# A change to a kernel

A Trainium2 kernel in raw Bass. Each change is traced through the code before it is run; then its result is given, and at the end why.

## The inputs

From the reference program:

~~~python
D_MODEL = 1024
BATCH = 1
SEQ = 256
DEPTH = 2
HEAD_DIM = 64
SB_HEADS = (3 * D_MODEL) // (8 * HEAD_DIM)
FOX_HEADS = (3 * D_MODEL) // (8 * HEAD_DIM)
SB_DIM = SB_HEADS * HEAD_DIM
FOX_DIM = FOX_HEADS * HEAD_DIM
POOL_WINDOWS = (2, 4, 8, 16)
POOL_DIM = D_MODEL // 4
POOL_GROUP = POOL_DIM // len(POOL_WINDOWS)
MIX_DIM = SB_DIM + FOX_DIM + POOL_DIM
SPLIT_POINTS = [SB_DIM, 2 * SB_DIM, 3 * SB_DIM,
                3 * SB_DIM + FOX_DIM, 3 * SB_DIM + 2 * FOX_DIM, 3 * SB_DIM + 3 * FOX_DIM,
                3 * SB_DIM + 3 * FOX_DIM + FOX_HEADS]
C_IN = 3 * SB_DIM + 3 * FOX_DIM + FOX_HEADS + POOL_DIM
Q_BLOCK = 128
MEM_LEN = 256
XA_HEADS = 4
XA_HEAD_DIM = D_MODEL // XA_HEADS
D_FF = ((8 * D_MODEL // 3 + 255) // 256) * 256
N_EXPERTS = 8
TOP_K = 2
MOE_BLOCK = 256
N_DENSE = (DEPTH + 1) // 2
N_MOE = DEPTH // 2
EPS = 1e-6
kernel_name = 'hymba_sb_fox_pool_moe_trunk'
_drawn_inputs = setup_inputs
def setup_inputs(seed: int = 0) -> dict:
    key = jax.random.key(seed)
    ks = jax.random.split(key, 26)
    f32 = jnp.float32
    def nrm(k, shape, fan_in):
        return jax.random.normal(k, shape, f32) * (fan_in ** -0.5)
    def gain(k, shape):
        return 1.0 + 0.05 * jax.random.normal(k, shape, f32)
    return {
        'x': jax.random.normal(ks[0], (BATCH, SEQ, D_MODEL), f32),
        'mem': jax.random.normal(ks[1], (BATCH, MEM_LEN, D_MODEL), f32),
        'mix_norm_pre': gain(ks[2], (DEPTH, D_MODEL)),
        'mix_norm_post': gain(ks[3], (DEPTH, D_MODEL)),
        'w_in': nrm(ks[4], (DEPTH, D_MODEL, C_IN), D_MODEL),
        'b_forget': 2.0 + 0.5 * jax.random.normal(ks[5], (DEPTH, FOX_HEADS), f32),
        'pool_w': nrm(ks[6], (DEPTH, len(POOL_WINDOWS), POOL_GROUP, POOL_GROUP), POOL_GROUP),
        'pool_scale': 1.0 + 0.1 * jax.random.normal(ks[7], (DEPTH, POOL_DIM), f32),
        'w_out': nrm(ks[8], (DEPTH, MIX_DIM, D_MODEL), MIX_DIM),
        'xa_norm_pre': gain(ks[9], (DEPTH, D_MODEL)),
        'xa_norm_post': gain(ks[10], (DEPTH, D_MODEL)),
        'mem_norm': gain(ks[11], (DEPTH, D_MODEL)),
        'xa_wq': nrm(ks[12], (DEPTH, D_MODEL, D_MODEL), D_MODEL),
        'xa_wkv': nrm(ks[13], (DEPTH, D_MODEL, 2 * D_MODEL), D_MODEL),
        'xa_wo': nrm(ks[14], (DEPTH, D_MODEL, D_MODEL), D_MODEL),
        'ffn_norm_pre': gain(ks[15], (DEPTH, D_MODEL)),
        'ffn_norm_post': gain(ks[16], (DEPTH, D_MODEL)),
        'dense_w_gate': nrm(ks[17], (N_DENSE, D_MODEL, D_FF), D_MODEL),
        'dense_w_up': nrm(ks[18], (N_DENSE, D_MODEL, D_FF), D_MODEL),
        'dense_w_down': nrm(ks[19], (N_DENSE, D_FF, D_MODEL), D_FF),
        'router_w': nrm(ks[20], (N_MOE, D_MODEL, N_EXPERTS), D_MODEL),
        'moe_w_gate': nrm(ks[21], (N_MOE, N_EXPERTS, D_MODEL, D_FF), D_MODEL),
        'moe_w_up': nrm(ks[22], (N_MOE, N_EXPERTS, D_MODEL, D_FF), D_MODEL),
        'moe_w_down': nrm(ks[23], (N_MOE, N_EXPERTS, D_FF, D_MODEL), D_FF),
    }
def setup_inputs(seed=0):
    import zlib
    import numpy as np
    out = dict(_drawn_inputs(seed))
    spreads = {}
    factors = {}
    for name, (base, spread) in spreads.items():
        noise = np.random.default_rng([zlib.crc32(name.encode()), seed]).standard_normal(out[name].shape)
        drawn = base * np.exp(spread * noise) if base else spread * noise
        out[name] = __import__('jax').numpy.asarray(drawn.astype(out[name].dtype))
    for name, factor in factors.items():
        out[name] = (out[name] * factor).astype(out[name].dtype)
    return out
~~~

## The kernel

This version passes the check below. Parts that the changes do not touch are left out, as marked.

~~~python
from contextlib import ExitStack, nullcontext
import numpy as np
import concourse.bass as bass
from concourse import mybir
ALU = mybir.AluOpType
ACT = mybir.ActivationFunctionType
AX_X = mybir.AxisListType.X
F32 = mybir.dt.float32
F32R = mybir.dt.float32r
I32 = mybir.dt.int32
U32 = mybir.dt.uint32
P = 128
D = 1024
SEQ = 256
DEPTH = 2
# ... lines 16 to 44 left out
QUARTER = P // 4
# ... lines 46 to 49 left out
GROUPS = 4
# ... lines 51 to 56 left out
MOST = {0: QUARTER, 1: HALF_BLOCK, 2: P, **WIDE_SLOTS}
# ... lines 58 to 83 left out
C_IDENT, C_EPS, C_FIRST = 0, 128, 132
# ... lines 85 to 92 left out
def of_step(s):
    return 2 if s < WIDE_STEPS - 1 else 1
def in_stream():
    order = []
    for u, (_, start, stop) in enumerate(UNITS):
        for s in range(start, stop):
            for kind in ("gate", "up"):
                order += [(u, kind, s, i) for i in range(of_step(s))]
            if s > start:
                order += [(u, "down", s - 1, i) for i in range(of_step(s - 1))]
        order += [(u, "down", stop - 1, i) for i in range(of_step(stop - 1))]
# ... lines 104 to 108 left out
def piece(u, kind, s, i=0):
    return PLACE_OF[u, kind, s, i]
def is_last(u, s):
    return s == UNITS[u][2] - 1
ROWS_AT = {WIDE_STEPS: {(1, "up"): 0, (2, "up"): 1, (3, "up"): 2, (4, "up"): 3, (5, "up"): "spread"},
           WIDE_STEPS // 2: {(0, "up"): 0, (1, "up"): 1, (1, "out"): 2, (2, "up"): 3, (2, "mid"): "spread"}}
def rows_at(u, s, where):
    _, start, stop = UNITS[u]
    what = ROWS_AT[stop - start].get((s - start, where))
    return None if u + 1 == COUNT_UNITS and what != "spread" else what
def lay_out(given):
# ... lines 120 to 133 left out
        at = slice(n * FFC, (n + 1) * FFC)
# ... lines 135 to 137 left out
    for u, (e, start, stop) in enumerate(UNITS):
        for s in range(start, stop):
            n = of_step(s)
            at = slice(s * WIDE, s * WIDE + n * FFC)
            for i in range(n):
                rows = slice(i * (D // n), (i + 1) * (D // n))
                for kind, name in (("gate", "moe_w_gate"), ("up", "moe_w_up")):
                    put(piece(u, kind, s, i), given[name][0, e][rows, at])
                first = s * WIDE + i * FFC
                put(piece(u, "down", s, i), given["moe_w_down"][0, e][first:first + FFC])
# ... lines 148 to 153 left out
def constants():
# ... lines 155 to 161 left out
    for b in (0, SEQ):
        c[:, C_STRICT + b:C_STRICT + b + P] = i < j
        c[:, C_MIN + b:C_MIN + b + P] = np.where(i < j, 0.0, LOW)
        c[:, C_CAUSAL + b:C_CAUSAL + b + P] = np.where(j <= i, 0.0, LOW)
# ... lines 166 to 171 left out
def build(nc, a, out, consts_dram):
    with ExitStack() as ctx:
        def sb(name, shape, dt=F32):
            return ctx.enter_context(nc.sbuf_tensor(name, shape, dt))
        def sem(name):
            return ctx.enter_context(nc.semaphore(name))
        banks = ctx.enter_context(nc.psum_tensor("banks", [P, BANKS, HALF], F32))
# ... lines 179 to 204 left out
        with ExitStack() as as_parts:
            turned_parts = as_parts.enter_context(nc.sbuf_tensor("turned_parts", [P, 2, GROUPS, P], F32R))
# ... lines 207 to 222 left out
        ident = cst[:, C_IDENT:C_IDENT + P]
# ... lines 224 to 269 left out
        place_g = view(after_heads, 3072, TT, SEQ)
# ... lines 271 to 347 left out
        mixed = sem("mixed")
# ... lines 349 to 351 left out
        hidden_turned = sem("hidden_turned")
        hT_half, hT_ready = sem("hT_half"), sem("hT_ready")
        gpre_in, router_ready = sem("gpre_in"), sem("router_ready")
        row_gained, row_high, row_low = sem("row_gained"), sem("row_high"), sem("row_low")
        x_by_dve = sem("x_by_dve")
        rest_silu, rest_hidden, rest_turned, rest_ready = (
            sem(f"rest_{n}") for n in ("silu", "hidden", "turned", "ready"))
        rest_done, half_done = sem("rest_done"), sem("half_done")
# ... lines 360 to 365 stand in the diff
        chosen_ready = sem("chosen_ready")
        rank_full, rank_ready = sem("rank_full"), sem("rank_ready")
        place_ready, place_g_ready = sem("place_ready"), sem("place_g_ready")
        gathered, x_ready = sem("gathered"), sem("x_ready")
        spread_full, spread_ready = sem("spread_full"), sem("spread_ready")
        sum_full, sum_added = sem("sum_full"), sem("sum_added")
# ... lines 372 to 406 left out
        def split_tile(layer, stage, i):
# ... lines 408 to 412 left out
            for j in range(2):
                d = 2 * i + j
                g = GAIN_OF[stage] + KT * layer + d
                high, low = (mix_high, mix_low) if stage == "xaT" else (x_high, x_low)
                parts.append((high[:, d, :], src[:, j * SEQ:(j + 1) * SEQ], gcols[:, g:g + 1], low[:, d, :]))
# ... lines 418 to 442 left out
        def width(s):
            return of_step(s) * FFC
        def blocks_per_step(s):
            return width(s) // P
        def wait_mixed(eng, c):
            eng.wait_ge(mixed, MIXER + (c - c_moe + 1))
        def step_at(e, s):
            return STEPS + step_of(e, s)
        def step_of(e, s):
            return STEPS_BEFORE[e] + s - UNITS[e][1]
        def blocks_of(groups):
            return 1 if groups < 3 else 2
        def turned_of(s):
            return view(banks[:, 7, :], 0, GROUPS, P)[:, 0:2 * of_step(s), :]
        def turned_wide(s):
            both = banks[:, 4:6, :].rearrange("p a b -> p (a b)")
            return view(both, 0, GROUPS, SEQ)[:, 0:2 * of_step(s), :]
        def halves_at(e, s):
            at = 2 if is_last(e, s) else 0
            return range(at, at + of_step(s))
# ... lines 463 to 468 left out
        def experts(eng, name, do):
            for e in range(COUNT_UNITS):
# ... lines 471 to 475 left out
                if here == 0:
                    eng.br_cond(tokens < QUARTER + 1, f"{name}_class0_{e}", f"{name}_over0_{e}")
# ... lines 478 to 485 left out
        def other_classes(eng, name, do):
            for e in range(COUNT_UNITS):
                tokens, here, before = counts[name][e], STRAIGHT.get(e, 1), chosen_in[name][e]
                def choose(label, classes):
# ... lines 490 to 495 left out
                    choose(f"of{rest}", classes[1:])
# ... lines 497 to 515 left out
        def halves_of_output(dst, blocks):
            if blocks == 1:
# ... lines 518 to 533 left out
        def halves(e, kind, s):
            return [(piece(e, kind, s, i), half) for i in range(of_step(s)) for half in range(2)]
# ... lines 536 to 613 left out
        def _(pool):
# ... lines 615 to 630 left out
            for layer in range(DEPTH):
# ... lines 632 to 635 left out
                for h in range(HEADS):
                    at = decay_rows(h, 32)
                    chain(pool.tensor_scalar(fox_q[at, h, :], ones[at, :], ident[at, at.start + h:at.start + h + 1], None,
# ... lines 639 to 661 left out
            last = DEPTH - 1
            pool.wait_ge(xa_mix, XH * DEPTH)
            pool.dma_start(gpre, a["ffn_norm_pre"][last:last + 1, :].to_broadcast([P, D])).then_inc(gpre_in, 16)
            def gated_places(e):
                n = UNITS[e][0]
                pool.wait_ge(spread_full, e)
                for t in range(TT):
                    g = gate[:, t, n:n + 1]
                    for slots in (slice(0, QUARTER), slice(P, SEQ)):
                        pool.tensor_scalar(place_g[:, t, slots], iota[:, slots], rank[:, t, n:n + 1], g, ALU.is_equal, ALU.mult)
                    for i, again in enumerate(rank_again):
                        slots = slice((i + 1) * QUARTER, (i + 2) * QUARTER)
                        ins = pool.tensor_scalar(place_g[:, t, slots], iota[:, slots], again[:, t, n:n + 1], g,
# ... lines 675 to 688 left out
        def _(act):
# ... lines 690 to 694 left out
            def move(out_, in_, scale=1.0):
                return act.activation(out_, in_, ACT.Copy, scale=scale)
# ... lines 697 to 710 left out
            def rms_part(n, t, block, blocks, src):
                width = D // blocks
# ... lines 713 to 718 left out
                if block < blocks - 1:
# ... lines 720 to 812 left out
            def take_hidden(c, r, n, first=False, last=False):
                act.wait_ge(hidden_ready, n + 1)
                if last:
# ... lines 816 to 823 left out
            def step(layer, c, r, n, ahead=(0, 1, 2), last=False):
# ... lines 825 to 829 left out
                if last:
                    take_hidden(c, r, n, last=True)
                split_next(1)
                if not last:
# ... lines 834 to 845 left out
            def dense(layer, c):
# ... lines 847 to 851 left out
                step(layer, c + MIXER - 4, 0, STEPS - 1, last=True)
                act.preload_act_table_set("natural_log_exp_and_others")
                square_output(layer, c + MIXER - 1)
            def take_rows(e, pair, bank):
                act.wait_ge(gathered, ROW_PAIRS * e + pair + 1)
                both = token_rows[:, e % 2, 2 * pair:2 * pair + 2, :].rearrange("p a b -> p (a b)")
                move(both, banks[:, bank, :]).then_inc(x_ready, 1)
            def expert(e, groups):
                blocks, bank = blocks_of(groups), rows_bank(groups)
                def take_silu(s):
                    wait_mixed(act, piece(e, "gate", s, of_step(s) - 1))
                    if groups == 0:
                        used = slice(0, QUARTER * blocks_per_step(s))
                        ins = act.activation(inner[s % 2][used, 0:P], banks[used, 4, 0:P], ACT.Silu)
                    elif groups == 1:
                        ins = act.activation(inner[s % 2][:, 0:width(s) // 2], banks[:, 4, 0:width(s) // 2], ACT.Silu)
                    elif groups < GROUPS:
                        ins = act.activation(inner[s % 2][:, 0:width(s)], banks[:, 4, 0:width(s)], ACT.Silu)
# ... lines 870 to 885 stand in the diff
                    wait_mixed(act, piece(e, "down", last, of_step(last) - 1))
                    move(*halves_of_output(y_sb, blocks)[0]).then_inc(y_first, 1)
                def take_rest(s):
                    act.wait_ge(rest_done, piece(e, "up", s, of_step(s) - 1) - c_moe + 1)
                    used = slice(0, QUARTER * blocks_per_step(s))
                    act.activation(inner_rest[s % 2][used, :], banks[used, 6, 0:P], ACT.Silu).then_inc(rest_silu, 1)
# ... lines 892 to 894 left out
                            wait_mixed(act, c - 2)
                        else:
                            act.wait_ge(half_done, c - 2 - c_moe + 1)
                    if half == 0:
                        wait_loaded(act, c)
                    move(high_half(c, half), raw_half(c, half)).then_inc(half_high, 1)
# ... lines 901 to 906 stand in the diff
                        act.wait_ge(x_ready, len(FIRST_BY_ACT))
                    else:
                        act.wait_ge(x_ready, ROW_PAIRS * (e + 1))
                    move(rows_high[:, :, :], token_rows[:, e % 2, :, 0:P]).then_inc(rows_high_ready, 1)
                    for c, half in halves(e, "gate", start):
                        make_high(c, half)
                    for s in range(start, stop):
                        ups = halves(e, "up", s)
                        downs = halves(e, "down", s - 1) if s > start else []
# ... lines 916 to 919 left out
                        if s > start:
                            take_turned(s - 1)
                        make_high(*ups[-1])
                        for c, half in downs[:-1]:
                            make_high(c, half)
                        next_rows(s, "up")
                        if s > start:
                            make_high(*downs[-1])
                        if s < last:
# ... lines 929 to 939 stand in the diff
                if groups == 3:
                    return split_expert()
                act.nop().then_inc(rest_silu, stop - start)
# ... lines 943 to 948 stand in the diff
                        next_rows(s, where)
                take_output()
            act.preload_act_table_set("natural_log_exp_and_others")
            act.dma_start(gcols[:, :], a["gains"]).then_inc(vectors_in, 16)
            for layer in range(DEPTH):
                pre(layer, 0)
                if layer == 0:
                    split(0, 0)
                    act.wait_ge(vectors_in, 16)
                    act.nop().then_inc(tile_act, 1)
# ... lines 959 to 1032 left out
        def _(dve):
# ... lines 1034 to 1051 left out
            def move(out_, in_, scale=1.0):
                return dve.tensor_scalar(out_, in_, scale, None, ALU.mult)
            def low(out_, in_, high, gain=None):
                if gain is None:
                    return dve.tensor_tensor(out_, in_, plain(high), ALU.subtract)
                return dve.scalar_tensor_tensor(out=out_, in0=in_, scalar=gain, in1=plain(high), op0=ALU.mult,
                                                op1=ALU.subtract)
            def split(layer, c, r=0):
                dve.wait_ge(high_ready, r * RAW + (c + 1))
                low(low_at(c), raw_at(c), high_at(c)).then_inc(low_ready, 1)
            def take(layer, stage, i):
                n = tile(layer, stage, i)
                if splits(layer, stage):
                    dve.wait_ge(tile_high, highs_before(n) + 1)
                    for high, src, gain, dst in split_tile(layer, stage, i):
                        ins = low(dst, src, high, gain)
# ... lines 1068 to 1097 left out
            def decay(layer):
# ... lines 1099 to 1106 left out
                for h in range(HEADS):
                    dve.tensor_scalar(fox_q[decay_rows(h, 0), h, :], fc, ident[0:HEADS, h:h + 1], None, ALU.mult)
# ... lines 1109 to 1131 left out
            def heads(layer):
                for i in range(1, HEADS + 2):
# ... lines 1134 to 1142 left out
                    if i >= 2 and i % 2 == 1:
                        pair = (i - 3) // 2
                        dve.wait_ge(sb_high, PAIRS * layer + pair + 1)
                        low(mix_low[:, pair, :], head_bank(layer, 7)[:, 0:SEQ], mix_high[:, pair, :]).then_inc(sb_mix, 1)
                        dve.wait_ge(fox_high, PAIRS * layer + pair + 1)
                        low(mix_low[:, PAIRS + pair, :], head_bank(layer, 6)[:, 0:SEQ],
# ... lines 1149 to 1162 left out
            def xa_heads(layer):
                for i in range(2, XH + 2):
# ... lines 1165 to 1169 left out
                    low(mix_low[:, both, :].rearrange("p a b -> p (a b)"), cross_bank(layer, 4 + j % 2),
# ... lines 1171 to 1178 left out
            def take_hidden(n, last=False):
                dve.wait_ge(hT_half, n + 1)
                high, dst = hT_last if last else (hT_high, hT_low)
                low(dst, hidden, high).then_inc(hT_ready, 1)
            def step(layer, c, r, n, ahead=(0, 1, 2), last=False):
# ... lines 1184 to 1186 left out
                if not isinstance(n, int) or n:
                    dve.wait_ge(hT_ready, n)
# ... lines 1189 to 1192 left out
                if last:
                    take_hidden(n, True)
                split_next(1)
                if not last:
# ... lines 1197 to 1218 left out
            def dense(layer, c):
# ... lines 1220 to 1224 left out
                step(layer, c + MIXER - 4, 0, STEPS - 1, last=True)
# ... lines 1226 to 1234 left out
            def expert(e, groups):
                blocks = blocks_of(groups)
                def multiply(s):
                    dve.wait_ge(silu_ready, step_at(e, s) + 1)
                    wait_mixed(dve, piece(e, "up", s, of_step(s) - 1))
                    if groups == 0:
                        used = slice(0, QUARTER * blocks_per_step(s))
# ... lines 1242 to 1249 left out
                def take_turned(s):
                    dve.wait_ge(hidden_turned, step_at(e, s) + 1)
                    if groups == 0:
                        ins = move(turned[:, halves_at(e, s)[0], 0:QUARTER * blocks_per_step(s)],
                                   banks[:, 7, 0:QUARTER * blocks_per_step(s)])
                    elif groups == 1:
                        parts = halves_at(e, s)
                        ins = move(turned[:, parts[0]:parts[-1] + 1, 0:P], turned_of(s)[:, 0:len(parts), :])
                    elif groups == 2:
                        ins = move(turned[:, 0:2 * of_step(s), columns_at(e, s)], turned_of(s))
                    elif groups == 3:
                        dve.wait_ge(turned_high, step_of(e, s) + 1)
                        some = slice(0, blocks_per_step(s))
                        ins = low(turned_parts[:, 1, some, :], turned_of(s), turned_parts[:, 0, some, :])
                    else:
                        ins = move(turned[:, 0:2 * of_step(s), :], turned_wide(s))
                    ins.then_inc(hT_ready, 1)
                start, stop = UNITS[e][1:]
                last = stop - 1
                def take_output():
                    wait_mixed(dve, piece(e, "down", last, of_step(last) - 1))
                    move(*halves_of_output(y_sb, blocks)[1]).then_inc(y_second, 1)
                def add_shares(which):
# ... lines 1273 to 1278 stand in the diff
                    rest = inner_rest[s % 2][used, :]
                    dve.tensor_tensor(rest, rest, banks[used, 6, P:2 * P], ALU.mult).then_inc(rest_hidden, 1)
                def take_rest(s):
                    dve.wait_ge(rest_turned, step_of(e, s) + 1)
                    used = slice(0, QUARTER * blocks_per_step(s))
                    move(turned_rest[:, used], banks[:, 6, 2 * P:3 * P][:, used]).then_inc(rest_ready, 1)
                def make_low(c, half):
# ... lines 1286 to 1288 left out
                    low(low_half(c, half), raw_half(c, half), high_half(c, half)).then_inc(half_low, 1)
                def split_expert():
                    dve.wait_ge(rows_high_ready, e + 1)
                    low(rows_low[:, e % 2, :, 0:P], token_rows[:, e % 2, :, 0:P], rows_high[:, :, :]).then_inc(rows_low_ready, 1)
                    for c, half in halves(e, "gate", start):
                        make_low(c, half)
                    for s in range(start, stop):
                        ups = halves(e, "up", s)
                        downs = halves(e, "down", s - 1) if s > start else []
# ... lines 1298 to 1300 left out
                        if s > start:
                            take_turned(s - 1)
# ... lines 1303 to 1307 left out
                            make_low(c, half)
                        multiply(s)
                        if s > start:
                            make_low(*downs[-1])
                        else:
                            add_shares((2, 3))
# ... lines 1314 to 1323 stand in the diff
                if groups == 3:
                    return split_expert()
                dve.nop().then_inc(rest_hidden, stop - start)
# ... lines 1327 to 1332 stand in the diff
                    if s == start:
                        add_shares((0, 1))
                    multiply(s)
                    if s == start:
                        add_shares((2, 3))
                    if groups == GROUPS:
                        take_turned(s)
                if groups < GROUPS:
                    take_turned(last)
                take_output()
            def route_rows():
# ... lines 1344 to 1347 left out
                for t in range(TT):
                    dve.wait_ge(row_high, t + 1)
                    low(xn_low[:, t, :], xn[:, t, :], xn_high[:, t, :]).then_inc(row_low, 1)
                move(strict_one, strict[:, 0:P])
                chain(move(every_one, ones[:, 0:P]))
            def route():
# ... lines 1354 to 1386 left out
                dve.tensor_scalar(up_to_quarter, counted, QUARTER + 0.5, None, ALU.is_lt)
                chain(dve.tensor_scalar(up_to_half, counted, HALF_BLOCK + 0.5, None, ALU.is_lt))
                for t in range(TT):
                    for again, fits, shift in ((rank_again[0], up_to_quarter, QUARTER), (rank_again[1], up_to_half, HALF_BLOCK)):
# ... lines 1391 to 1393 left out
                for t in range(TT):
                    ins = dve.scalar_tensor_tensor(out=rank_again[2][:, t, :], in0=up_to_quarter, scalar=float(QUARTER),
# ... lines 1396 to 1401 left out
            for layer in range(DEPTH):
# ... lines 1403 to 1410 left out
                low(f_low, w_forget[:, layer, :, :], f_high).then_inc(forget_low, 1)
# ... lines 1412 to 1479 left out
        def _(pe):
            def bank(n):
# ... lines 1482 to 1497 left out
            def keep_busy(dst, times):
                for _ in range(times):
                    pe.transpose(dst[:, 0:P], ident, ident)
            def turn_stage(layer, stage, src, ready, count):
                for t in range(TT):
                    pe.wait_ge(ready, count - TT + t + 1)
                    for i in range(COUNT[stage]):
                        n = tile(layer, stage, i)
                        dst = banks[:, n % BANKS, :] if t else bank(n)
                        for j in range(2):
                            ins = pe.transpose(dst[:, j * SEQ + t * P:j * SEQ + (t + 1) * P],
                                               src[:, t, (2 * i + j) * P:(2 * i + j + 1) * P], ident)
                        if t == TT - 1:
                            ins.then_inc(tile_full, 1)
            def pieces(layer, stage, tokens=None, x=x_parts, turned=None, of=None):
                for i in range(COUNT[stage]) if of is None else of:
# ... lines 1514 to 1523 left out
                    dst = bank(n)[:, 0:FFC]
# ... lines 1525 to 1553 left out
            def heads(layer):
                for i in range(1, HEADS + 2):
                    if 2 <= i < HEADS:
                        head_front(layer, i)
                    if i <= HEADS:
# ... lines 1559 to 1569 left out
                        for m in range(3):
                            ins = pe.transpose(head_bank(layer, 5)[:, m * P:(m + 1) * P],
                                               fox_p[:, j % 2, m * P:(m + 1) * P], ident)
# ... lines 1573 to 1575 left out
                    if i >= 2:
                        j, n = i - 2, HEADS * layer + i - 2
                        out_rows, pairs = own_rows(j), PAIRS * layer + j // 2
                        for kind, b, wt, ready, moved, done in ((0, 7, sb_w, sb_wt, sb_mix, sb_out),
                                                                (1, 6, fox_pT, fox_pt, fox_mix, fox_out)):
                            pe.wait_ge(ready, n + 1)
# ... lines 1582 to 1598 left out
            def xa_heads(layer):
                for i in range(1, XH + 2):
# ... lines 1601 to 1604 left out
                    if i <= XH:
# ... lines 1606 to 1609 left out
                        for m in range(TT):
                            for t in range(TT):
                                ins = pe.transpose(cross_bank(layer, 2 + j % 2)[:, m * SEQ + t * P:m * SEQ + (t + 1) * P],
                                                   x_p[:, j % 2, t * SEQ + m * P:t * SEQ + (m + 1) * P], ident)
# ... lines 1614 to 1645 left out
            def down(c, at, n, begin=False, halves=False):
                wait_parts(c)
                pe.wait_ge(hT_ready, n + 1)
# ... lines 1649 to 1659 left out
            def step(c, at, n, begin=False):
                gate_or_up(c, at, 0, before=n)
                gate_or_up(c + 1, (at + 1) % SPLIT, 1, before=n)
                down(c + 2, (at + 2) % SPLIT, n - 1, begin)
            def gather(e, pair, bank):
                pe.wait_ge(place_ready, TT * (e + 1))
                for d in (2 * pair, 2 * pair + 1):
                    for h, part in enumerate((xn_high, xn_low)):
                        for t in range(TT):
                            ins = pe.matmul(banks[:, bank, d % 2 * SEQ:(d % 2 + 1) * SEQ], part[:, t, d * P:(d + 1) * P],
# ... lines 1670 to 1672 left out
            def share(e, halves):
                pe.wait_ge(spread_ready, e + 1)
                pe.wait_ge(y_first, e + 1)
                pe.wait_ge(y_second, e + 1)
                def add(blocks):
                    for i in halves:
                        t, hh = i // 2, i % 2
                        for m in range(blocks):
                            ins = pe.matmul(banks[:, i, :], spread[:, m, t * P:(t + 1) * P],
                                            y_sb[:, m, hh * HALF:(hh + 1) * HALF], start=(m == 0), stop=(m == blocks - 1))
# ... lines 1683 to 1687 left out
            def expert(e, groups):
                blocks, bank = blocks_of(groups), rows_bank(groups)
                x = token_rows[:, e % 2, :, :]
                start, stop = UNITS[e][1:]
                last = stop - 1
                rows_pending = [None]
                def wait_first_rows(i):
                    pe.wait_ge(x_ready, i + 1)
                    pe.wait_ge(x_by_dve, i + 1)
                    if i:
                        pe.nop().then_inc(x_ready, len(FIRST_BY_DVE))
                def plain_product(dst, stay, move, start, stop):
                    return pe.matmul(dst, stay, move, start=start, stop=stop, skip_group_check=True)
                def columns(half, s):
                    kind, dst = ("gate", "up")[half], banks[:, 4 + half, :]
                    per, w = KT // of_step(s), width(s)
                    for i in range(of_step(s)):
                        c = piece(e, kind, s, i)
# ... lines 1706 to 1709 left out
                        for k in range(per):
                            first, last = i == 0 and k == 0, i == of_step(s) - 1 and k == per - 1
                            if groups == 0:
                                for q in range(blocks_per_step(s)):
                                    ins = plain_product(dst[q * QUARTER:(q + 1) * QUARTER, 0:P], x[:, i * per + k, 0:QUARTER],
                                                        wt[:, k, q * P:(q + 1) * P], first, last)
                            elif groups == 1:
                                for h in range(2):
                                    own = slice(h * HALF_BLOCK, (h + 1) * HALF_BLOCK)
                                    ins = plain_product(dst[own, 0:w // 2], x[:, i * per + k, 0:HALF_BLOCK],
                                                        wt[:, k, h * (w // 2):(h + 1) * (w // 2)], first, last)
                            elif groups == 2:
                                ins = plain_product(dst[:, 0:w], x[:, i * per + k, 0:P], wt[:, k, :], first, last)
                            else:
                                for b in range(blocks):
                                    ins = plain_product(banks[:, 4 + 2 * half + b, 0:w], x[:, i * per + k, b * P:(b + 1) * P],
                                                        wt[:, k, :], first, last)
                        ins.then_inc(mixed, 1)
                def rest_columns(half, s):
                    kind, per = ("gate", "up")[half], KT // of_step(s)
                    for i in range(of_step(s)):
                        c = piece(e, kind, s, i)
# ... lines 1732 to 1735 left out
                        for k in range(per):
                            for q in range(blocks_per_step(s)):
                                ins = plain_product(banks[q * QUARTER:(q + 1) * QUARTER, 6, half * P:(half + 1) * P],
                                                    x[:, i * per + k, P:P + QUARTER], wt[:, k, q * P:(q + 1) * P],
                                                    i == 0 and k == 0, i == of_step(s) - 1 and k == per - 1)
# ... lines 1741 to 1743 left out
                def split_columns(which, s):
                    kind, dst = ("gate", "up")[which], banks[:, 4 + which, 0:width(s)]
                    per = KT // of_step(s) // 2
                    at = 0
                    for c, half in halves(e, kind, s):
                        pe.wait_ge(half_low, half_number(c, half) + 1)
                        w_h, w_l = (view(t, 0, per, width(s)) for t in (high_half(c, half), low_half(c, half)))
                        for k in range(per):
                            ins = product(dst, (rows_high[:, at, :], rows_low[:, e % 2, at, 0:P]), (w_h[:, k, :], w_l[:, k, :]),
# ... lines 1753 to 1760 stand in the diff
                        c = piece(e, "down", s, i)
                        for j in range(FPS):
                            pe.wait_ge(half_low, half_number(c, j) + 1)
                            w_h, w_l = high_half(c, j), low_half(c, j)
                            for hh in range(2):
                                half = slice(hh * HALF, (hh + 1) * HALF)
                                ins = product(banks[:, hh, :], [turned_parts[:, n, 2 * i + j, :] for n in range(2)],
                                              (w_h[:, half], w_l[:, half]), s == start and i == 0 and j == 0, True)
                            count_half(ins, j)
                def turn(s):
                    pe.wait_ge(hidden_ready, step_at(e, s) + 1)
                    if groups == GROUPS:
                        for b in range(blocks):
                            for j in range(blocks_per_step(s)):
                                ins = pe.transpose(turned_wide(s)[:, j, b * P:(b + 1) * P], inner_wide[:, b, j * P:(j + 1) * P],
                                                   ident)
                    else:
                        for j in range((1, of_step(s))[groups] if groups < 2 else blocks_per_step(s)):
                            ins = pe.transpose(turned_of(s)[:, j, :], inner[s % 2][:, j * P:(j + 1) * P], ident)
                    ins.then_inc(hidden_turned, 1)
                def turn_rest(s):
                    pe.wait_ge(rest_hidden, step_of(e, s) + 1)
                    pe.transpose(banks[:, 6, 2 * P:3 * P], inner_rest[s % 2], ident).then_inc(rest_turned, 1)
                def outputs(s, of=None):
                    pe.wait_ge(hT_ready, step_at(e, s) + 1)
                    if e and s == start:
                        pe.wait_ge(sum_added, 4 * e)
                    for i in range(of_step(s)) if of is None else of:
                        c = piece(e, "down", s, i)
# ... lines 1790 to 1792 left out
                        for hh in range(2):
                            half = slice(hh * HALF, (hh + 1) * HALF)
                            if groups == 1:
                                for j in range(FPS):
                                    own = slice(j * HALF_BLOCK, (j + 1) * HALF_BLOCK)
                                    at = halves_at(e, s)
                                    if of_step(s) == 2:
# ... lines 1800 to 1802 left out
                                    ins = plain_product(banks[own, hh, :], stay, wt[:, j, half], first, True)
                            elif groups == 2:
                                for j in range(FPS):
                                    ins = plain_product(banks[:, hh, :], turned[:, 2 * i + j, columns_at(e, s)], wt[:, j, half],
                                                        first and j == 0, True)
                            else:
                                for b in range(blocks):
                                    for j in range(FPS):
                                        ins = plain_product(banks[:, 2 * b + hh, :], turned[:, 2 * i + j, b * P:(b + 1) * P],
                                                            wt[:, j, half], first and j == 0, True)
                        ins.then_inc(mixed, 1)
                def quarter_outputs(s, of=range(2)):
                    pe.wait_ge(hT_ready, step_at(e, s) + 1)
                    if e and s == start:
                        pe.wait_ge(sum_added, 4 * e)
                    for hh in of:
                        for q in range(blocks_per_step(s)):
                            if hh == 0 and q % 2 == 0:
                                wait_loaded(pe, piece(e, "down", s, q // 2))
                            own = slice(q * QUARTER, (q + 1) * QUARTER)
                            wt = view(raw_at(piece(e, "down", s, q // 2)), 0, FPS, D)
                            ins = plain_product(banks[own, hh, :], turned[:, halves_at(e, s)[0], own],
# ... lines 1825 to 1827 left out
                def rest_outputs(s):
                    pe.wait_ge(rest_ready, step_of(e, s) + 1)
                    if e and s == start:
                        pe.wait_ge(sum_added, 4 * e)
                    for i in range(of_step(s)):
                        wait_loaded(pe, piece(e, "down", s, i))
                    for hh in range(2):
                        for q in range(blocks_per_step(s)):
                            own = slice(q * QUARTER, (q + 1) * QUARTER)
                            wt = view(raw_at(piece(e, "down", s, q // 2)), 0, FPS, D)
                            ins = plain_product(banks[own, 2 + hh, :], turned_rest[:, own],
# ... lines 1839 to 1855 stand in the diff
                    if what == "spread":
                        pe.wait_ge(spread_ready, e + 1)
                    elif what is not None:
                        pe.wait_ge(x_ready, ROW_PAIRS * (e + 1) + what + 1)
                def next_rows(s, where):
                    what = rows_at(e, s, where)
                    if what is None:
                        return
# ... lines 1864 to 1870 stand in the diff
                    for s in range(start, stop):
                        if s == start + 1:
                            ahead = pe.mark_branch_hint_location()
                        pe.wait_ge(hT_ready, step_at(e, s))
                        columns(0, s)
                        if e and s == start:
# ... lines 1877 to 1881 left out
                        turn(s)
                        for where in ("up", "out", "mid"):
                            next_rows(s, where)
                    outputs(last)
                    wait_rows_taken()
                    return ahead
                def split_expert():
                    for s in range(start, stop):
                        if s == start + (stop - start) // 2:
                            ahead = pe.mark_branch_hint_location()
                        if s > start:
                            pe.wait_ge(rest_ready, step_of(e, s))
# ... lines 1894 to 1899 left out
                        pe.wait_ge(silu_ready, step_at(e, s))
                        split_columns(0, s)
                        if s > start:
                            wait_rows_taken()
                            turn(s - 1)
                        elif e:
                            share(e - 1, (0, 1))
                        turn_rest(s)
                        split_columns(1, s)
                        if s > start:
                            pe.wait_ge(hT_ready, step_at(e, s - 1) + 1)
                        elif e:
                            share(e - 1, (2, 3))
# ... lines 1913 to 1927 stand in the diff
                if groups == 3:
                    return split_expert()
                pe.nop().then_inc(rest_turned, stop - start)
                pe.nop().then_inc(rest_done, PIECES_BEFORE[e + 1] - PIECES_BEFORE[e])
                pe.nop().then_inc(half_done, PIECES_BEFORE[e + 1] - PIECES_BEFORE[e])
                if groups == GROUPS:
                    return serial_expert()
                which = quarter_outputs if groups == 0 else outputs
                for s in range(start, stop):
                    if s == start + (stop - start) // 2:
                        ahead = pe.mark_branch_hint_location()
                    pe.wait_ge(silu_ready, step_at(e, s))
# ... lines 1940 to 1942 left out
                    if s > start:
                        wait_rows_taken()
                        turn(s - 1)
# ... lines 1946 to 1948 left out
                    if s > start:
                        pe.wait_ge(hT_ready, step_at(e, s - 1) + 1)
                    next_rows(s, "up")
                    if s == last:
                        which(s - 1, range(1))
                        next_rows(s, "mid")
                        wait_rows_taken()
                        turn(s)
# ... lines 1957 to 1960 left out
                which(last)
                return ahead
            pe.wait_ge(ident_in, 16)
            pe.nop().then_inc(tile_full, 1)
            keep_busy(banks[:, 0, :], AT_START)
            for layer in range(DEPTH):
                turn_stage(layer, "mixT", xn, xn_ready, TT * (3 * layer + 1))
                if layer == 0:
                    keep_busy(bank(tile(layer, "u")), BEHIND_TURN)
                pieces(layer, "u", turned="mixT")
                dst = bank(tile(layer, "f"))
# ... lines 1972 to 1982 left out
                for c in range(COUNT["pool"]):
                    pe.matmul(bank(tile(layer, "pool", c))[:, 0:SEQ], poolw[:, layer, c, :], pool_r[:, c, :],
                              start=True, stop=True).then_inc(tile_full, 1)
                pieces(layer, "v", x_parts, of=range(4))
# ... lines 1987 to 1990 left out
                pieces(layer, "v", x_parts, of=range(4, COUNT["v"]))
# ... lines 1992 to 1996 left out
                pieces(layer, "xq", x=mix_parts, of=range(6))
# ... lines 1998 to 2000 left out
                pieces(layer, "xq", x=mix_parts, of=range(6, COUNT["xq"]))
                xa_heads(layer)
                pieces(layer, "xo", mix_parts)
                keep_busy(bank(tile(layer, "ffT")), BEHIND_XO)
                turn_stage(layer, "ffT", xn, xn_ready, TT * (3 * layer + 3))
                c = first_piece(layer) + PIECES
                if layer == 0:
# ... lines 2008 to 2012 left out
                    down(c + MIXER - 1, 2, STEPS - 1, halves=True)
                    pe.nop().then_inc(hidden_turned, STEPS)
# ... lines 2015 to 2062 left out
~~~

## The check

Each version is built for the chip and then run in the instruction-level simulator with its race detector on. The run must end, and the outputs must be finite and agree with the reference within bounds. A version can fail by a data race, a semaphore race, a deadlock, NaN or inf, wrong values, a read of memory that it has not written, or a refusal by the build. The simulator fills memory that was never written with NaN and refuses most reads of bytes that still belong to an earlier tile. The race detector takes semaphore waits and drains, with what follows from them, as order. Queue order serves between TensorE's matmuls and transposes, except in the row-tile case below; on another engine it does not order a compute instruction's write after an earlier compute instruction's read, whatever the distance. It also counts as data races, when nothing orders them, two engines on one PSUM bank and 32-partition quadrant, reads included; two matmuls from different row tiles of one tiling mode into one bank and quadrant; and two Pool instructions in which different Q7 cores both read or both write the same 16 partitions, the cores being counted from each operand's start partition. A wait on an engine's compute instruction covers its earlier compute instructions. Most reads of SBUF or PSUM bytes last written under another tensor's name are refused, padding included.

## Change 1, to the kernel above

~~~diff
--- before.py
+++ after.py
@@ -360,6 +360,7 @@
         half_high, half_low = sem("half_high"), sem("half_low")
         rows_high_ready, rows_low_ready = sem("rows_high_ready"), sem("rows_low_ready")
         turned_high = sem("turned_high")
+        first_high, first_turned = sem("first_high"), sem("first_turned")
         y_first, y_second = sem("y_first"), sem("y_second")
         logits_full = sem("logits_full")
         gap_ready, gap_exp = sem("gap_ready"), sem("gap_exp")
@@ -870,16 +871,16 @@
                     else:
                         ins = act.activation(inner_wide[:, :, 0:width(s)], banks[:, 4:6, 0:width(s)], ACT.Silu)
                     ins.then_inc(silu_ready, 1)
-                def take_spread():
+                def take_spread(at):
                     act.wait_ge(spread_full, e + 1)
                     move(spread[:, 0:blocks, :].rearrange("p a b -> p (a b)"),
-                         banks[:, bank, 0:blocks * SEQ]).then_inc(spread_ready, 1)
+                         banks[:, at, 0:blocks * SEQ]).then_inc(spread_ready, 1)
                 start, stop = UNITS[e][1:]
                 last = stop - 1
                 def next_rows(s, where):
                     what = rows_at(e, s, where)
                     if what == "spread":
-                        take_spread()
+                        take_spread(5 if groups == 3 and where == "mid" else bank)
                     elif what is not None:
                         take_rows(e + 1, what, bank)
                 def take_output():
@@ -901,6 +902,16 @@
                 def take_turned(s):
                     act.wait_ge(hidden_turned, step_at(e, s) + 1)
                     move(turned_parts[:, 0, 0:blocks_per_step(s), :], turned_of(s)).then_inc(turned_high, 1)
+                def take_last_turned():
+                    act.wait_ge(hidden_turned, step_at(e, last) + 1)
+                    if of_step(last) == 2:
+                        move(turned_parts[:, 0, 0:2, :], turned_of(last)[:, 0:2, :]).then_inc(first_high, 1)
+                    else:
+                        move(turned_parts[:, 0, 0:2, :], turned_of(last)).then_inc(turned_high, 1)
+                        act.nop().then_inc(first_high, 1)
+                def take_rest_turned():
+                    wait_mixed(act, piece(e, "down", last - 1, 1))
+                    move(turned_parts[:, 0, 2:4, :], turned_of(last)[:, 2:4, :]).then_inc(turned_high, 1)
                 def split_expert():
                     if e == 0:
                         act.wait_ge(x_by_dve, len(FIRST_BY_DVE))
@@ -929,11 +940,13 @@
                             for c, half in halves(e, "gate", s + 1):
                                 make_high(c, half)
                         next_rows(s, "out")
+                    take_last_turned()
                     next_rows(last, "mid")
                     downs = halves(e, "down", last)
                     for c, half in downs[:2]:
                         make_high(c, half)
-                    take_turned(last)
+                    if of_step(last) == 2:
+                        take_rest_turned()
                     for c, half in downs[2:]:
                         make_high(c, half)
                     take_output()
@@ -943,6 +956,7 @@
                 act.nop().then_inc(turned_high, stop - start)
                 act.nop().then_inc(half_high, 2 * (PIECES_BEFORE[e + 1] - PIECES_BEFORE[e]))
                 act.nop().then_inc(rows_high_ready, 1)
+                act.nop().then_inc(first_high, 1)
                 for s in range(start, stop):
                     take_silu(s)
                     for where in ("up", "out", "mid"):
@@ -1273,6 +1287,17 @@
                     if e:
                         for i in which:
                             add_share(e - 1, i)
+                def take_last_turned():
+                    if of_step(last) == 2:
+                        dve.wait_ge(first_high, e + 1)
+                        low(turned_parts[:, 1, 0:2, :], turned_of(last)[:, 0:2, :],
+                            turned_parts[:, 0, 0:2, :]).then_inc(first_turned, 1)
+                    else:
+                        take_turned(last)
+                        dve.nop().then_inc(first_turned, 1)
+                def take_rest_turned():
+                    dve.wait_ge(turned_high, step_of(e, last) + 1)
+                    low(turned_parts[:, 1, 2:4, :], turned_of(last)[:, 2:4, :], turned_parts[:, 0, 2:4, :]).then_inc(hT_ready, 1)
                 def multiply_rest(s):
                     dve.wait_ge(rest_silu, step_of(e, s) + 1)
                     used = slice(0, QUARTER * blocks_per_step(s))
@@ -1314,10 +1339,12 @@
                         if s < last:
                             for c, half in halves(e, "gate", s + 1):
                                 make_low(c, half)
+                    take_last_turned()
                     downs = halves(e, "down", last)
                     for c, half in downs[:2]:
                         make_low(c, half)
-                    take_turned(last)
+                    if of_step(last) == 2:
+                        take_rest_turned()
                     for c, half in downs[2:]:
                         make_low(c, half)
                     take_output()
@@ -1327,6 +1354,7 @@
                 dve.nop().then_inc(rest_ready, stop - start)
                 dve.nop().then_inc(half_low, 2 * (PIECES_BEFORE[e + 1] - PIECES_BEFORE[e]))
                 dve.nop().then_inc(rows_low_ready, 1)
+                dve.nop().then_inc(first_turned, 1)
                 for s in range(start, stop):
                     if s > start and groups < GROUPS:
                         take_turned(s - 1)
@@ -1753,8 +1781,9 @@
                                           at == 0, at == KT - 1)
                             at += 1
                         count_half(ins, half)
-                def split_outputs(s, of=None):
-                    pe.wait_ge(hT_ready, step_at(e, s) + 1)
+                def split_outputs(s, of=None, ready=True):
+                    if ready:
+                        pe.wait_ge(hT_ready, step_at(e, s) + 1)
                     if e and s == start:
                         pe.wait_ge(sum_added, 4 * e)
                     for i in range(of_step(s)) if of is None else of:
@@ -1839,17 +1868,17 @@
                                                 wt[:, q % 2, hh * HALF:(hh + 1) * HALF], s == start, True)
                             if hh and q % 2:
                                 ins.then_inc(rest_done, 1)
-                def scatter():
+                def scatter(at_bank):
                     pe.wait_ge(place_g_ready, TT * (e + 1))
                     for m in range(blocks):
                         for t in range(TT):
                             at = slice(m * SEQ + t * P, m * SEQ + (t + 1) * P)
                             if groups == 3 and m:
                                 for q in range(4):
-                                    ins = plain_product(banks[q * QUARTER:(q + 1) * QUARTER, bank, at],
+                                    ins = plain_product(banks[q * QUARTER:(q + 1) * QUARTER, at_bank, at],
                                                         place_g[:, t, P:P + QUARTER], ident, True, True)
                             else:
-                                ins = pe.transpose(banks[:, bank, at], place_g[:, t, m * P:(m + 1) * P], ident)
+                                ins = pe.transpose(banks[:, at_bank, at], place_g[:, t, m * P:(m + 1) * P], ident)
                     ins.then_inc(spread_full, 1)
                 def wait_rows_taken():
                     what, rows_pending[0] = rows_pending[0], None
@@ -1864,7 +1893,7 @@
                     wait_rows_taken()
                     rows_pending[0] = what
                     if what == "spread":
-                        scatter()
+                        scatter(5 if groups == 3 and where == "mid" else bank)
                     else:
                         gather(e + 1, what, bank)
                 def serial_expert():
@@ -1913,15 +1942,21 @@
                         next_rows(s, "up")
                         if s == last:
                             split_outputs(s - 1, range(1))
+                            wait_rows_taken()
+                            turn(s)
                             next_rows(s, "mid")
                             rest_outputs(s)
                             split_outputs(s - 1, range(1, 2))
-                            wait_rows_taken()
-                            turn(s)
                         elif s > start:
                             split_outputs(s - 1)
                             next_rows(s, "out")
-                    split_outputs(last)
+                    if of_step(last) == 2:
+                        pe.wait_ge(first_turned, e + 1)
+                        split_outputs(last, range(1), False)
+                        split_outputs(last, range(1, 2))
+                    else:
+                        split_outputs(last)
+                    wait_rows_taken()
                     return ahead
                 if e:
                     pe.wait_ge(x_ready, ROW_PAIRS * (e + 1))
~~~

### Trace

1. Hunks in order.
 - New semaphores `first_high`, `first_turned`.
 - ACT `take_spread(at)`: reads bank `at`, which is 5 for class 3 at "mid".
 - ACT `take_last_turned` and `take_rest_turned`: bank 7 to `turned_parts[:, 0, 0:2]` and `[:, 0, 2:4]`.
 - ACT tail of `split_expert` reordered; one nop on `first_high` for other classes.
 - DVE twins on `turned_parts[:, 1, ...]`, tail reordered; one nop on `first_turned`.
 - PE `split_outputs(..., ready)`, `scatter(at_bank)`, bank 5 at "mid".
 - PE last step: `turn(s)` before the spread; last outputs taken in two halves; `wait_rows_taken()` at the end.

2. Shapes. `D_FF` is (2730+255)//256*256 = 2816, so with 512-wide steps there are six, of which s = 0..4 have `of_step` 2 and s = 5 has 1. `ROWS_AT` has units of six and of three steps. A unit over 0..2 has last = 2, `of_step(last)` 2, and takes the new branch. A unit ending at 5 takes the other.

3. Does the spread in bank 5 hit live data? Bank 5 holds the up product, read by DVE `multiply(last)`. `turn(last)` does `pe.wait_ge(hidden_ready, step_at(e, s) + 1)` before `next_rows(s, "mid")`, so the multiply has ended. ACT waits `spread_full` e+1, and the new `wait_rows_taken()` at the end waits `spread_ready` e+1 before the next unit's up columns. Both sides use the same expression for the bank. In a six-step unit the spread is at (5, "up") and stays in `bank` on both engines. Closed.

4. Is bank 7 free for the earlier `turn(last)`? Turned data of s-1 is covered by `pe.wait_ge(hT_ready, step_at(e, s - 1) + 1)`. Rows gathered at "up" (item 3 for a three-step unit) are covered by the added `wait_rows_taken()`. The value of `rows_bank(3)` is left out, but either way that wait covers it.

5. Are the `turned_parts` writes ordered after PE's reads for last-1? Columns 0:2 are read by `split_outputs(s - 1, range(1))`, which PE issues before `turn(last)`. ACT's wait on `hidden_turned` covers those matmuls, since a wait on a PE matmul or transpose covers its earlier ones. DVE's part 1 follows `first_high`, so it is ordered too. Columns 2:4 are read by `split_outputs(s - 1, range(1, 2))`; ACT waits `wait_mixed(act, piece(e, "down", last - 1, 1))`, and DVE follows through `turned_high`. Closed for SBUF.

6. Can the tail deadlock? For last = 2, PE's down(1,0) needs lows from `downs[:-1]`, made by DVE before `multiply(2)`. `turn(2)` needs that multiply. ACT then takes columns 0:2 and increments `first_high`; DVE follows and increments `first_turned`. PE meanwhile scatters, does `rest_outputs(2)` and down(1,1). Down(1,1) needs the low of `downs[-1]`, which DVE made before its `take_last_turned`. ACT's highs for down(2,0) wait on c-2 = down(1,0), done. ACT then passes on down(1,1). No cycle. DVE's `take_rest(2)` call for the rest rows lies in left-out lines, which the diff does not alter.

7. Counts. `turned_high` and `hT_ready` still get one increment per step: for `of_step` 2 from the rest takes, for 1 from `take_last_turned`. `first_high` and `first_turned` get one per unit in every class, since `if groups == 3: return split_expert()` stands before the nops. In the `of_step` 1 branch a nop is no completion signal, but neither DVE nor PE waits on these semaphores there. The next unit's nop comes after `take_output()`, which waits for the last down product. Closed.

8. PE's last outputs. For i = 0, `first_turned` e+1 covers DVE's low of 0:2 and, through `first_high`, ACT's high. For i = 1, `hT_ready` for last covers 2:4. The `ready=False` call skips no needed wait.

9. Bank 7 is now read in four instructions by two engines: ACT 0:2, DVE 0:2, ACT 2:4, DVE 2:4. All cover 128 partitions, and `turned_of(s)` is wholly `banks[:, 7, :]`. ACT 0:2 before DVE 0:2: `first_high`. ACT 2:4 before DVE 2:4: `turned_high`. What orders DVE 0:2 before ACT 2:4? The Trainium skill's PSUM page says that ScalarE and VectorE reads of one bank and quadrant collide even in disjoint columns, so an edge is needed.

10. Search for that edge in ACT's waits after `first_high`.
 - `take_spread(5)` waits `spread_full`. The scatter follows PE's `turn(2)` and Pool's `place_g_ready`; neither waits for DVE's 0:2 low.
 - `make_high` for down(2,0), both halves: `half_done` or `mixed` of c-2 = down(1,0), issued by PE before `turn(2)`. `wait_loaded` is a load's wait; the load issue code is left out, and no printed line ties it to `first_turned` or to this low.
 - `wait_mixed` for down(1,1): PE waited there on `half_low` of down(1,1), whose last DVE increment, `make_low(*downs[-1])`, precedes `take_last_turned` on DVE. `rest_outputs` waits `rest_ready` for step 2, asked for by PE before its last product; its DVE call is not in the printed tail, so it is from the loop, earlier too.
 PE's wait on `first_turned` comes only after down(1,1), and ACT never waits `first_turned`. No edge is found.

11. Before the change ACT took all four blocks in one move and DVE read only after `turned_high`; ACT's next read of bank 7 followed a PE write behind `hT_ready`. The unordered pair is therefore new. In time DVE may well finish first, as ACT has the spread and two highs between, but a race is judged by order from waits.

12. Is the branch reached? It needs a class 3 unit with last = 2. `STRAIGHT`, `UNITS` and the token counts are left out. The three-step table with its "mid" entry and the deliberate class 3 handling make it likely, not certain. If no such unit runs, the remaining changes are ordered.

13. Weighing: bank 5 reuse, buffer reuse, counts and progress hold. The fault that stands is ACT's `turned_of(last)[:, 2:4, :]` read against DVE's `turned_of(last)[:, 0:2, :]` read in bank 7, same quadrants, with no wait between. The forecast is a data race as a PSUM bank conflict, subject to that class and unit being run.

Verdict before the run: it fails with a data race (chance of passing: 17 in 100).

### Result

The version failed with a data race.

~~~text
PsumBankConflict: PSUM bank conflict (core 0): Activation READ(banks) and the earlier DVE READ(banks) both use PSUM bank 7, partitions 0-31, and nothing orders them: the earlier instruction is DVE instruction #648 and engine Activation is only synchronized with DVE instructions through #647.
Prior Instruction I-6316 : DVE TensorTensor wait:S[first_high]>=2 out=[dt.float32r@turned_parts_set+512:[[1024, 128], [1, 256]]] in=[dt.float32@banks_set+3584:[[4096, 128], [1, 256]], dt.float32@turned_parts_set:[[1024, 128], [1, 256]]] op=AluOpType.subtract  update:S[first_turned]++1
Current Instruction I-2270 : ACT Activation wait:S[mixed]>=82 out=[dt.float32r@turned_parts_set+256:[[1024, 128], [1, 256]]] in=[dt.float32@banks_set+3840:[[4096, 128], [1, 256]], 0, 1, 0] func=ActivationFunctionType.Copy  update:S[turned_high]++1
~~~

## Trying a fix

Steps 9 and 10 found this. DVE #648 is the low of blocks 0:2, `first_high` >= 2 giving e = 1; I-2270 is ACT's move of blocks 2:4, waiting `mixed` >= 82. ACT is ordered only through #647, so it needs a wait on `first_turned`.

~~~diff
--- before.py
+++ after.py
@@ -911,4 +911,5 @@
                         act.nop().then_inc(first_high, 1)
                 def take_rest_turned():
+                    act.wait_ge(first_turned, e + 1)
                     wait_mixed(act, piece(e, "down", last - 1, 1))
                     move(turned_parts[:, 0, 2:4, :], turned_of(last)[:, 2:4, :]).then_inc(turned_high, 1)
~~~

`first_turned` gets one increment per unit, so `e + 1` covers DVE's low of blocks 0:2 before ACT reads 2:4. That low needs only `first_high`, which ACT has already given, so no cycle arises. The next unit's increment follows the last down product, hence this wait. DVE's second low stays behind `turned_high`. The remaining risk is another conflict hidden by this one, perhaps in bank 5 or in left-out lines. Chance of passing: 88 in 100.

The patched version passed the check.

The run confirms that the added wait closes the reported pair and that nothing else fails in this check; the patched version was not run on a chip. The patch cures the fault with the one missing edge and keeps the change. It gives up only the overlap of ACT's second move with DVE's first low. That no cycle arises is borne out by the finished run.

## Why change 1 failed

The deciding rule is in the check's text and the Trainium skill's PSUM page: ScalarE and VectorE may not access one bank and quadrant at once, reads and disjoint columns included. Before the change, one ACT move took the whole tile and DVE read only behind `turned_high`.

By that page a chip is exposed too: overlapping ScalarE and VectorE reads raise `PSUM_COLLISION` and mostly return wrong data. Whether the two overlap in time here was not run.

The trace in hindsight. The forecast was right, and steps 9 and 10 decided it.

Step 12 left open whether a class 3 unit with a two-piece last step runs; the failing run shows that one does, with e = 1. Steps 6 and 10 leaned on left-out lines for the rest-row call on DVE and the load waits; step 4 holds whichever bank the rows use. The failing run settles the load waits, for this pair. The patched version passed, so this check found no fault in the rest-row call. Step 11's account of the old order agrees with the printed `take_turned`.

To carry over. When a PSUM bank's evacuation by ScalarE and VectorE is split into column parts, check that waits, direct or through another engine, order each access by one engine against each access by the other in the same quadrant. Where the engines take turns, that needs order in both directions. Disjoint columns of one bank and quadrant still conflict, reads included.
